# A change to a kernel

A Trainium2 kernel in raw Bass. Each change is traced through the code before it is run; then its result is given, and at the end why.

## The inputs

From the reference program:

~~~python
D_MODEL = 1024
BATCH = 1
SEQ = 256
DEPTH = 2
HEAD_DIM = 64
EPS = 1e-6
MLA_HEADS = 8
MLA_NOPE = 64
MLA_ROPE = 32
MLA_V = 64
Q_LORA = 384
KV_LORA = 256
ROPE_THETA = 10000.0
Q_BLOCK = 128
DIL_HEADS = 8
DIL_PATTERNS = ((128, 1), (512, 4), (2048, 16))
DIL_BLOCK = max(w // d for (w, d) in DIL_PATTERNS)
MOBA_HEADS = 16
MOBA_BLOCK = 256
MOBA_TOPK = 3
MOBA_QCHUNK = 16
D_FF = 4 * D_MODEL
PLE_DIM = 256
N_EVEN = (DEPTH + 1) // 2
N_ODD = DEPTH // 2
EVEN_IN = Q_LORA + KV_LORA + MLA_ROPE + 3 * DIL_HEADS * HEAD_DIM
EVEN_MIX = MLA_HEADS * MLA_V + DIL_HEADS * HEAD_DIM
ODD_MIX = MOBA_HEADS * HEAD_DIM
GRID_W = 64
CTX_LEN = 256
CONV_W = 1024
CONV_K = 3
N_HEADS = 8
N_KV_HEADS = 2
HEAD_DIM_2 = 128
GROUP = N_HEADS // N_KV_HEADS
ROPE_AXIS_DIM = HEAD_DIM_2 // 2
ROPE_PAIRS = ROPE_AXIS_DIM // 2
ATTN_SCALE = HEAD_DIM_2 ** -0.5
GLA_HEADS = 4
GLA_DK = D_MODEL // 2
GLA_DV = D_MODEL
GLA_DKH = GLA_DK // GLA_HEADS
GLA_DVH = GLA_DV // GLA_HEADS
GLA_RANK = 16
def setup_inputs(seed=0):
    out = dict(first_inputs(seed))
    for name, value in second_inputs(seed + 1).items():
        if name != "x":
            out[name + "_2"] = value
    return out
def setup_inputs(seed=0):
    import zlib
    import numpy as np
    out = dict(_drawn_inputs(seed))
    spreads = {}
    factors = {'e_cq_norm': 8.0,
     'e_ckv_norm': 5.026,
     'e_qn_nope': 8.0,
     'e_qn_rope': 8.0,
     'e_kn_nope': 8.0,
     'e_kn_rope': 8.0,
     'e_dil_qn': 5.114,
     'e_dil_kn': 5.759,
     'o_qn': 7.651,
     'o_kn': 5.922,
     'ple_norm': 6.004,
     'g_pre_2': 3.747,
     'g_post_2': 7.265,
     'q_norm_g_2': 200.0,
     'k_norm_g_2': 200.0,
     'b_decay_fwd_2': 64.0,
     'b_decay_bwd_2': 64.0,
     'gla_norm_g_2': 200.0,
     'b_gate_2': 8.0}
    for name, (base, spread) in spreads.items():
        noise = np.random.default_rng([zlib.crc32(name.encode()), seed]).standard_normal(out[name].shape)
        drawn = base * np.exp(spread * noise) if base else spread * noise
        out[name] = jnp.asarray(drawn.astype(out[name].dtype))
    for name, factor in factors.items():
        out[name] = (out[name] * factor).astype(out[name].dtype)
    return out
~~~

## The kernel

This version passes the check below. Parts that the changes do not touch are left out, as marked.

~~~python
from contextlib import ExitStack
import concourse.bass as bass
from concourse import mybir
F32 = mybir.dt.float32
F32R = mybir.dt.float32r
I32 = mybir.dt.int32
ALU = mybir.AluOpType
ACT = mybir.ActivationFunctionType
AX = mybir.AxisListType.X
P = 128
D = 1024
KC = D // P
S = 256
# ... lines 14 to 16 left out
BLK = 512
SLOTS = 4
# ... lines 19 to 23 left out
UNIT = 1024
STD = [(2, BLK)] * SLOTS
Q_LORA, KV_LORA, ROPE, NOPE, HD = 384, 256, 32, 64, 64
# ... lines 27 to 35 left out
class Tally:
    def __init__(self):
        self.base, self.i = {}, 0
    def now(self, sem):
        return self.base.get(sem.name, 0)
    def next(self, sem, n=1):
        self.base[sem.name] = self.base.get(sem.name, 0) + n
        return self.base[sem.name]
def layout(sizes):
    at, out = 0, {}
# ... lines 46 to 59 left out
def weight_plan(io):
    def std(w, row=lambda i: 0, col=lambda i: 0):
        return [(w, (lambda i, row=row, c=c: row(i) + 2 * c * P), col, 2, BLK) for c in range(SLOTS)]
# ... lines 63 to 66 left out
    def halves(w, order=(0, 1, 2, 3)):
# ... lines 68 to 76 left out
    for layer in range(2):
# ... lines 78 to 90 left out
AH, AKV, AD = 8, 2, 128
C_K = C_Q + AH * AD
C_V = C_K + AKV * AD
C_ZA = C_V + AKV * AD
GH, GDK, GDV, RANK = 4, 128, 256, 16
C_GQ = C_ZA + AH * AD
# ... lines 97 to 101 left out
ATTN_SCALE = AD ** -0.5
TOK = 2 * S
TT = TOK // P
# ... lines 105 to 110 stand in the diff
    def std(w, c0=0, per=0, width=BLK):
        return [(w, (lambda i, c=c: 2 * c * P), (lambda i: c0 + i * per), 2, width) for c in range(SLOTS)]
    def tall(w, c0):
        return (w, (lambda i: 0), (lambda i: c0), KC, P)
    def head(w, i):
        values = [(w, (lambda _, r=r: r * D // 2), (lambda _: C_GV + i * GDV), KC // 2, GDV) for r in range(2)]
        return [tall(w, C_GQ + i * GDK)] + values + [tall(w, C_ZG + i * P)]
    out = []
    for layer in range(2):
        w, n = io["w_in_2"][layer], layer
        def gated(name, b, br):
            return (f"{name}{n}", 1, [std(w, C_MG + b * D + half * BLK) for half in range(2)] + [std(br, half * BLK) for half in range(2)])
        out += [
            (f"gk{n}", 1, [std(w, C_GK)]), (f"gr{n}", 1, [std(w, C_R, width=P)]),
# ... lines 125 to 131 stand in the diff
            (f"out{n}", 1, [std(io["w_out_2"][layer], half * BLK) for half in range(2)]),
        ]
    return out
def sizes(quad):
    return [(k, w) for _, _, _, k, w in quad]
def mixer_kernel(nc, io, out):
    plan = weight_plan(io) + second_plan(io)
    quads = [(name, sizes(q)) for name, _, qs in plan for q in qs]
    with ExitStack() as ctx:
        def sb(name, shape, dt=F32):
            return ctx.enter_context(nc.sbuf_tensor(name, shape, dt))
        def sem(name):
            return ctx.enter_context(nc.semaphore(name))
        RAW = sb("RAW", [P, SLOTS, UNIT])
        WHI = sb("WHI", [P, SLOTS, UNIT], F32R)
        WLO = sb("WLO", [P, SLOTS, UNIT], F32R)
        ATH = sb("ATH", [P, KC, 2 * S], F32R)
        ATL = sb("ATL", [P, KC, 2 * S], F32R)
# ... lines 150 to 153 left out
        ARENA = sb("ARENA", [P, 19 * 1024])
        bank = [ctx.enter_context(nc.psum_tensor(f"bank{b}", [P, BLK], F32)) for b in range(8)]
        def col(name, i=0, rows=P):
            return COL[0:rows, COLS[name][0] + i:COLS[name][0] + i + 1]
        def cst(name):
            return CST[:, CONST[name][0]:CONST[name][0] + CONST[name][1]]
# ... lines 160 to 222 left out
        gemm_step = sem("gemm_step")
# ... lines 224 to 235 left out
        gated = sem("gated")
        zeroed = sem("zeroed")
        stored = sem("stored")
        BTH = sb("BTH", [P, KC, TOK], F32R)
        BTL = sb("BTL", [P, KC, TOK], F32R)
# ... lines 241 to 243 left out
        def at(base, n, pattern=None, **kw):
            a = ARENA[:, base:base + n]
            return a.rearrange(pattern, **kw) if pattern else a
# ... lines 247 to 272 left out
        MASK = at(6144, NMASK).bitcast(I32)
        WD = ARENA[0:2 * RANK + 1, 7168:8192].rearrange("p (d n) -> p d n", d=2)
        assert NMASK <= D
        Y = at(0, KC * TOK, "p (c n) -> p c n", c=KC)
        SIGZ = at(14336, KC * TOK)
        G = [at(base, 4 * TOK, "p (c n) -> p c n", c=4) for base in (10240, 4096)]
        WG = at(18944, TOK)
        ZRAW = [WG] + [a[:, i * TOK:(i + 1) * TOK] for a, i in ((GK, 0), (GK, 1), (GK, 2), (GQ, 0), (GQ, 1), (GQ, 2), (GK, 3))]
        GC = [P1.rearrange("p k d n -> p (k d) n"), G[1]]
        VA = at(4096, TT * AKV * AD, "p (t n) -> p t n", t=TT)
        K2 = at(5120, AKV * TOK, "p (k n) -> p k n", k=AKV)
        QG = at(10240, (AH + AKV) * TOK)
        KG = at(10240 + AH * TOK, AKV * TOK, "p (k n) -> p k n", k=AKV)
        SQQ = at(15360, AH * TOK)
        SQK = at(18432, AKV * TOK)
        DIAG = at(18432, AKV * TT * P, "p (k t n) -> p k t n", k=AKV, t=TT)
        QS = at(15360, 2 * TOK, "p (r n) -> p r n", r=2)
        PL = at(16384, 2 * NT * TOK, "p (r t n) -> p r t n", r=2, t=NT)
        PC = at(18432, 2 * NT * S, "p (r t n) -> p r t n", r=2, t=NT)
# ... lines 292 to 298 stand in the diff
        CV = at(14336, 4 * TOK, "p (c n) -> p c n", c=4)
        SIGC = at(16384, 4 * TOK)
        RSQ = STAT[:, 0:AH * TT + AKV * TT]
# ... lines 302 to 304 left out
        ctx_in, mask_in, wd_in = sem("ctx_in"), sem("mask_in"), sem("wd_in")
        ada_taken, x_ss, x_diag, x_turned, x_val, x_new = (sem(n) for n in ("ada_taken", "x_ss", "x_diag", "x_turned", "x_val", "x_new"))
        o_done, o_squared, g_bc, g_bcast = (sem(n) for n in ("o_done", "o_squared", "g_bc", "g_bcast"))
        sig_done, bt_ready, inputs_ready = sem("sig_done"), sem("bt_ready"), sem("inputs_ready")
# ... lines 309 to 315 stand in the diff
        out_rows = sem("out_rows")
        block = ctx.enter_context(nc.Block())
        @block.sync
        def _(sp):
            T = Tally()
            def load_modulation(layer, i, k):
                row, column = k % SLOTS * 2 * P, i * 2 * ADA_W + k // SLOTS * ADA_W
                src = io["w_ada_2"][layer][row:row + 2 * P, bass.ds(column, ADA_W)].rearrange("(c p) n -> p c n", p=P)
                sp.wait_ge(ada_used, T.next(ada_used))
                sp.dma_start(ADA[k % ADA_BUFS].rearrange("p (c n) -> p c n", c=2), src).then_inc(ada_landed[k % ADA_BUFS], 16)
            def load_quads(qs, i, modulation=None):
                for n, quad in enumerate(qs):
                    for slot, (w, row, column, k, width) in enumerate(quad):
# ... lines 329 to 334 left out
            for half in range(2):
                columns = slice(half * BLK, (half + 1) * BLK)
                sp.dma_start(h[:, :, columns], io["x"][0][:, columns].rearrange("(t p) n -> p t n", p=P)).then_inc(x_in[half], 16)
# ... lines 338 to 351 left out
        def _(pool):
            T = Tally()
            nc.gpsimd.memset(ZERO[:, :], 0.0).then_inc(zeroed, 1)
            def gla(layer):
                tq = TOK if layer == 0 else S
                steps = 4 + (len(LEVELS) - 1) * (tq // S) + 1
                for i in range(GH):
# ... lines 359 to 365 left out
                    pool.wait_ge(piece_out, (layer * (GH + 1) + i) * SLOTS + 1)
# ... lines 367 to 371 left out
        def _(act):
            T = Tally()
            act.dma_start(CST[:, 0:P], io["const"][:, 0:P]).then_inc(ident_in, 16)
            act.dma_start(COL[:, :], io["cols"]).then_inc(cols_in, 16)
            act.dma_start(FST[:, :], io["first"]).then_inc(first_in, 16)
            act.dma_start(POS[:, :], io["pos"]).then_inc(first_in, 16)
            act.dma_start(PIN[:, :, :], io["p"][0, 0].rearrange("(t p) n -> p t n", p=P)).then_inc(p_in, 16)
            act.dma_start(CST[:, P:NCONST], io["const"][:, P:NCONST]).then_inc(const_in, 16)
            def hi_unit(slot, k, width):
                act.wait_ge(raw_landed[slot], T.next(raw_landed[slot], 16))
                n = k * width
                nc.scalar.activation(WHI[:, slot, 0:n], RAW[:, slot, 0:n], ACT.Copy).then_inc(hi_split, 1)
            order = [q for _, q in quads] + [None]
            def segment(name, groups, work=lambda j, base: None, after={}):
                at = [n for n, _ in quads].index(name)
                n, qs = next((n, qs) for s, n, qs in plan if s == name)
                own = [q for q in quads if q[0] == name]
                nothing = lambda base: None
                def step(i, j, nxt):
                    base = T.now(gemm_step)
                    after.get((i, j, -1), nothing)(base)
                    for slot, (k, width) in enumerate(nxt or []):
                        if slot == SLOTS - 1:
                            work(j, base)
                        act.wait_ge(gemm_step, base + (slot + 1) * groups[j])
                        hi_unit(slot, k, width)
                        after.get((i, j, slot), nothing)(base)
                    if nxt is None:
                        work(j, base)
                    T.next(gemm_step, SLOTS * groups[j])
                for i in range(n):
                    T.i = i
                    for j in range(len(own)):
                        step(i, j, order[at] if j + 1 == len(own) and i + 1 < n else order[at + j + 1])
            def chunks_out(src, dst, gains=None):
                act.wait_ge(turned, T.next(turned))
                if gains is None:
                    nc.scalar.activation(dst, src[:, :].rearrange("p (c n) -> p c n", c=2), ACT.Copy).then_inc(chunk_val, 1)
# ... lines 410 to 425 left out
            def heads(pairs):
# ... lines 427 to 436 left out
                nc.scalar.activation(PIN.rearrange("p t n -> p (t n)"), bank[7][:, :], ACT.Copy).then_inc(p_val, 1)
# ... lines 438 to 464 left out
            def e_in_work(j, base):
                if j == 0:
# ... lines 467 to 469 left out
                    nc.scalar.activation(CTMP, COL[:, COLS["cond"][0]:COLS["cond"][0] + 2 * KC], ACT.Sigmoid).then_inc(cond_sig, 1)
# ... lines 471 to 492 left out
            for layer in range(2):
# ... lines 494 to 501 left out
                if layer == 0:
# ... lines 503 to 508 left out
                    act.dma_start(PIN[:, :, :], io["p"][1, 0].rearrange("(t p) n -> p t n", p=P)).then_inc(p_in, 16)
# ... lines 510 to 515 left out
                def relu(j, base):
                    if j < 2:
                        for c in range(4):
# ... lines 519 to 525 left out
                            nc.scalar.activation(ATH[:, 4 * j + c, S:2 * S], RELU[:, c, :], ACT.Square).then_inc(hid_ready, 1)
# ... lines 527 to 548 left out
                if layer:
                    act.wait_ge(ada_taken, 2)
                    act.drain()
                    act.dma_start(CTX, io["ctx_2"][0].rearrange("(t p) n -> p t n", p=P)).then_inc(ctx_in, 16)
                    act.dma_start(MASK, io["mask"]).then_inc(mask_in, 16)
# ... lines 554 to 560 left out
            def load_decay(layer):
                for d, name in enumerate(("fwd", "bwd")):
                    act.dma_start(WD[d * RANK:(d + 1) * RANK, d, :], io[f"w_decay_{name}_2"][layer]).then_inc(wd_in, 16)
                    act.dma_start(WD[2 * RANK:2 * RANK + 1, d, :], io[f"b_decay_{name}_2"][layer:layer + 1, :]).then_inc(wd_in, 16)
            act.wait_ge(inputs_ready, 1)
            load_decay(0)
            for layer in range(2):
                tq = TOK if layer == 0 else S
                nq = tq // P
                act.dma_start(TRIRAW, io["tri"]).then_inc(tri_in, 16)
# ... lines 571 to 573 left out
                nc.scalar.activation(TRI, TRIRAW, ACT.Copy).then_inc(tri_ready, 1)
                segment(f"gr{layer}", [1])
                def sigmoid_z(room, halves=2):
                    def work(j, base):
                        half = T.i if halves == 2 else 0
                        for c in range(4):
                            act.wait_ge(gemm_step, base + 4 * (SLOTS - 1) + c + 1)
                            nc.scalar.activation(room[:, bass.ds(half * 4 * TOK + c * TOK, tq)], bank[c][:, 0:tq], ACT.Sigmoid) \
                                .then_inc(sig_done, 1)
                    return work
                nb = tq // S
                def gla_abs(b0=2):
                    act.wait_ge(g_pre, T.next(g_pre))
                    nc.scalar.activation(LOGS[:, 0, :], bank[b0][:, :], ACT.Abs).then_inc(g_abs, 1)
                    act.wait_ge(g_min, T.next(g_min, 2) - 1)
                    nc.scalar.activation(LOGS[:, 1, :], bank[b0 + 1][:, :], ACT.Abs).then_inc(g_abs, 1)
# ... lines 590 to 625 left out
                def taken(q, u):
# ... lines 627 to 634 left out
                    nc.scalar.activation(dst, src, ACT.Copy, scale=scale).then_inc(piece_out, 1)
# ... lines 636 to 674 left out
                next_hi(GH, 1)
                gla_last(GH - 1)
                for u in (2, 3):
# ... lines 678 to 685 stand in the diff
                    nc.scalar.activation(SIGZ[:, z * TOK:z * TOK + tq], ZRAW[z][:, 0:tq], ACT.Sigmoid).then_inc(sig_done, 1)
                def sigmoid_g(b, rooms=G):
# ... lines 688 to 693 stand in the diff
                                nc.scalar.activation(rooms[j][:, c, 0:tq], bank[c][:, 0:tq], ACT.Sigmoid,
                                                     bias=col("b_gate_2", (layer * 3 + b) * KC + j * 4 + c)).then_inc(bank_free[c], 1)
                    return work
                segment(f"mgc{layer}", [4] * 4, sigmoid_g(2, GC))
                def square_heads(room, count, w):
                    def work(j, base):
                        block = j
                        for c in range(count):
                            act.wait_ge(gemm_step, base + count * (SLOTS - 1) + c + 1)
                            nc.scalar.activation(room[:, bass.ds(block * 4 * TOK + c * TOK, w)], bank[c][:, 0:w], ACT.Square).then_inc(a_sq, 1)
                    return work
                segment(f"k{layer}", [AKV], square_heads(SQK, AKV, TOK))
                segment(f"q{layer}", [4, 4], square_heads(SQQ, 4, tq))
# ... lines 707 to 715 left out
                def turned_out(r):
                    act.wait_ge(a_turned, T.next(a_turned))
                    for t in range(NT):
                        last = nc.scalar.activation(PLT[:, r, :, t * P:(t + 1) * P],
                                                    bank[3 * r + t][:, :].rearrange("p (s n) -> p s n", s=TT), ACT.Copy)
                    if nq > NT:
# ... lines 722 to 734 stand in the diff
                segment(f"conv{layer}", [4] * 4, conv_z)
                segment(f"mga{layer}", [4] * 4, sigmoid_g(0))
                tiles = [(1, 0), (1, 1), (0, 0), (0, 1)][4 - nq:]
# ... lines 738 to 742 left out
                def gate_rows(base):
                    for b in range(nq):
                        act.wait_ge(g_bc, T.next(g_bc))
                        nc.scalar.activation(GBC[:, b // 2, b % 2 * BLK:(b % 2 + 1) * BLK], bank[4 + b][:, :], ACT.Copy).then_inc(bank_free[4 + b], 1)
# ... lines 747 to 768 left out
        def _(dve):
# ... lines 770 to 774 left out
            def lo(count, between=lambda: None):
                for _ in range(count):
                    slot, n = next(weights, (None, 0))
                    if n:
                        dve.wait_ge(hi_split, T.next(hi_split))
                        V.tensor_tensor(WLO[:, slot, 0:n], RAW[:, slot, 0:n], WHI[:, slot, 0:n], ALU.subtract).then_inc(lo_split, 1)
                    between()
# ... lines 782 to 796 left out
            def chunks_split(val, c, tok):
# ... lines 798 to 801 left out
                V.tensor_tensor(ATL[:, c:c + n, tok:tok + S], val, ATH[:, c:c + n, tok:tok + S], ALU.subtract).then_inc(at_ready, 1)
# ... lines 803 to 881 left out
            def query_rope(t):
# ... lines 883 to 886 left out
                gain = fst("rope_gains")[:, 0:ROPE].rearrange("p (o n) -> p o n", o=1)
# ... lines 888 to 897 left out
            def stage_mla(STAGE, par, e):
# ... lines 899 to 903 left out
                V.tensor_tensor(STAGE[:, par, NT:2 * NT, 0:NOPE], KV[:, :, bass.ds(e * (NOPE + HD), NOPE)],
                                bc(r[:, :, bass.ds(e + 2 * HEADS_E, 1)], NOPE), ALU.mult).then_inc(staged, 1)
# ... lines 906 to 925 left out
            def stage_pair(pairs, stage1, i):
                stage, _, e, _ = pairs[i]
                for par in range(2):
                    stage([STAGE0, stage1][i % 2], par, e + par)
            def heads(pairs, stage1, between):
                n = len(pairs)
                for i in range(n + 1):
                    if i < n:
                        _, bias, e, _ = pairs[i]
# ... lines 935 to 941 left out
                    if i == 0:
# ... lines 943 to 946 left out
                        V.tensor_tensor(BTL[:, 0:2, 0:S], value, BTH[:, 0:2, 0:S], ALU.subtract).then_inc(p_ready, 1)
# ... lines 948 to 1097 left out
            def x_split(v):
                for g in range(KC // 2):
# ... lines 1100 to 1103 left out
                    V.tensor_tensor(ATL[to], val, ATH[to], ALU.subtract).then_inc(at_ready, 1)
# ... lines 1105 to 1108 left out
            for layer in range(2):
# ... lines 1110 to 1203 left out
                if layer:
                    drain().then_inc(x_diag, 1)
                    V.memset(WD, 0.0).then_inc(inputs_ready, 1)
# ... lines 1207 to 1228 left out
            def split(dst, val, done):
                hi, lo = dst
                drain()
                V.tensor_copy(hi, val)
                drain()
                return V.tensor_tensor(lo, val, hi, ALU.subtract).then_inc(done, 1)
# ... lines 1235 to 1248 left out
            for layer in range(2):
# ... lines 1250 to 1256 left out
                def gate_block(i, room, times):
                    def silu(n, c):
                        dve.wait_ge(sig_done, T.next(sig_done))
                        z = room[:, bass.ds(n * 4 * TOK + c * TOK, tq)] if n is not None else room[:, c * TOK:c * TOK + tq]
                        freed(V.tensor_tensor(z, z, bank[c][:, 0:tq], ALU.mult), c)
                    whole = room[:, 0:4 * TOK] if room is SIGC else room[:, bass.ds(i * 4 * TOK, 4 * TOK)]
                    groups(None if room is SIGC else i, silu)
                    drain()
                    w = whole.rearrange("p (c n) -> p c n", c=4)[:, :, 0:tq]
# ... lines 1266 to 1275 stand in the diff
                def gla_min(b0=2):
                    dve.wait_ge(g_pre, T.next(g_pre))
                    V.tensor_scalar(P1[:, 1, 1, :], bank[b0 + 1][:, :], 0.0, None, ALU.min).then_inc(g_min, 1)
                    dve.wait_ge(g_abs, T.next(g_abs, 2) - 1)
                    V.tensor_scalar(P1[:, 1, 0, :], bank[b0][:, :], 0.0, None, ALU.min).then_inc(g_min, 1)
# ... lines 1281 to 1294 left out
                def gla_level(n, i):
                    q, key = (a[:, bass.ds(i * TOK, tq)] for a in (GQ, GK))
                    if n == 0:
                        dve.wait_ge(piece_out, (layer * (GH + 1) + i) * SLOTS + 1)
# ... lines 1299 to 1312 left out
                def gla_place(m):
# ... lines 1314 to 1316 left out
                    mask = MASK[:, m * P:(m + 1) * P].rearrange("p (o n) -> p o n", o=1).to_broadcast([P, nq, P])
# ... lines 1318 to 1352 left out
                def gla_gains(i):
# ... lines 1354 to 1357 left out
                    last.then_inc(g_normed, 1)
# ... lines 1359 to 1422 left out
                def gate_z(i):
                    w = SIGZ[:, i * 4 * TOK:(i + 1) * 4 * TOK].rearrange("p (c n) -> p c n", c=4)[:, :, 0:tq]
                    for c in range(4):
                        dve.wait_ge(sig_done, T.next(sig_done))
                        V.tensor_tensor(w[:, c, :], w[:, c, :], ZRAW[4 * i + c][:, 0:tq], ALU.mult)
                        if c % 2:
                            lo(1)
                    drain()
                    gla_times(i, w)
                    lo(1)
# ... lines 1433 to 1442 stand in the diff
                            freed(V.tensor_tensor(WG[:, 0:tq], g, o, ALU.mult), c)
                            drain()
                            V.tensor_tensor(y, y, WG[:, 0:tq], ALU.add)
                            drain()
                    for n in range(2):
# ... lines 1448 to 1462 stand in the diff
                def gain(hd):
# ... lines 1464 to 1470 stand in the diff
                nstat = AH * nq + AKV * TT
                kstat = slice(AH * nq, nstat)
                both = lambda name: cst(name).rearrange("p (o n) -> p o n", o=1).to_broadcast([P, AKV, S])
                def query_in(n, c):
                    head_in(QG[:, n * 4 * TOK + c * TOK:n * 4 * TOK + c * TOK + tq], c, tq)
                def key_scales():
                    dve.wait_ge(a_sums, T.next(a_sums))
                    V.tensor_scalar(RSV[:, kstat], bank[4][:, kstat], 1.0 / AD, EPS, ALU.mult, ALU.add)
                    drain()
                    rsqrt(RSQ[:, kstat], RSV[:, kstat], RSW[:, kstat])
                    for kv in range(AKV):
                        for t in range(TT):
                            n = AH * nq + kv * TT + t
# ... lines 1484 to 1486 left out
                    V.tensor_tensor(ROTW, both("sin"), bank[5][:, :].rearrange("p (k n) -> p k n", k=AKV), ALU.mult)
# ... lines 1488 to 1527 left out
                def maxima(hd):
                    r = hd % 2
                    dve.wait_ge(a_score, T.next(a_score))
                    for t in range(nq):
                        sc = bank[3 * r + t][:, :] if t < NT else bank[3 * r + 2][:, (t - NT) * S:(t - NT + 1) * S]
                        V.tensor_reduce(NM[:, r, t:t + 1], sc, AX, ALU.max, negate=True)
                    V.tensor_copy(SCL[:, r, 0:nq], RSQ[:, bass.ds(hd * nq, nq)])
                    drain()
                    V.tensor_tensor(NM[:, r, 0:nq], NM[:, r, 0:nq], SCL[:, r, 0:nq], ALU.mult).then_inc(a_max, 1)
                def divide(r):
                    dve.wait_ge(a_exp, T.next(a_exp))
                    V.reciprocal(RD[:, r, 0:nq], DN[:, r, 0:nq])
                    drain()
                    for t in range(nq):
                        pr = PL[:, r, t, :] if t < NT else PC[:, r, t - NT, :]
                        last = V.tensor_scalar(pr, pr, RD[:, r, t:t + 1], None, ALU.mult)
                    last.then_inc(a_norm, 1)
                def stored(hd):
# ... lines 1546 to 1565 stand in the diff
                    groups(i, lambda n, c: freed(V.tensor_copy(AB[:, c, 0:tq], bank[c][:, 0:tq]), c))
                    groups(i, lambda n, c: freed(V.tensor_copy(AC[:, c, 0:tq], bank[c][:, 0:tq]), c))
                    drain()
                    groups(i, lambda n, c: freed(V.tensor_tensor(PX[:, c, 0:tq], AC[:, c, 0:tq], bank[c][:, 0:tq], ALU.mult), c))
                    drain()
                    def tap(k, c):
                        return COL[:, bass.ds(i * 4 + (COLS["conv_w_2"][0] + (layer * 3 + k) * KC + c), 1)]
# ... lines 1573 to 1623 left out
        def _(pe):
# ... lines 1625 to 1628 left out
            def product(o, ah, al, bh, bl, start, stop, free=False):
                mm(o, ah, bh, start=start, stop=False, skip_group_check=free)
                mm(o, ah, bl, start=False, stop=False, skip_group_check=free)
                return mm(o, al, bh, start=False, stop=stop, skip_group_check=free)
            def unit(slot, ready=None):
                pe.wait_ge(lo_split, T.next(lo_split) + SLOTS)
                if ready is not None:
                    pe.wait_ge(*ready)
# ... lines 1637 to 1689 left out
            def turn_first():
                pe.wait_ge(h_ready, T.next(h_ready))
                pe.wait_ge(chunk_val, T.now(turned))
# ... lines 1693 to 1696 left out
            def heads(pairs, stages, order):
# ... lines 1698 to 1707 left out
                ready = next_ready()
                ready = [ready[1], ready[1], ready[2], ready[3]]
                for par in range(2):
                    pe.wait_ge(bank_free[par], T.now(bank_free[par]) + 1)
                operands(0)
                pe.wait_ge(p_in, 16 * (layer + 1))
                pe.wait_ge(chunk_val, T.now(turned))
# ... lines 1715 to 1718 left out
                for par in range(2, 4):
                    pe.wait_ge(bank_free[par], T.now(bank_free[par]) + 1)
                for i in range(n + 1):
# ... lines 1722 to 1742 left out
                    if i > 0:
                        if i == 1:
                            pe.wait_ge(p_val, T.next(p_val))
                        _, value, e = pairs[i - 1]
# ... lines 1747 to 1760 left out
            ready = next_ready()
# ... lines 1762 to 1765 left out
            for layer in range(2):
                if layer == 0:
# ... lines 1768 to 1771 left out
                    pe.wait_ge(chunk_val, T.now(turned))
                    ready = next_ready()
# ... lines 1774 to 1782 left out
                    ready, turn_last = heads(dil + mla, [STAGE0, STAGE1[0]], (2, 3, 0, 1))
                else:
# ... lines 1785 to 1788 left out
                    ready, turn_last = heads(moba, [STAGE0, STAGE1[1]], (0, 1, 2, 3))
                first = [(at_ready, T.now(turned) + 1 + g + 1) for g in range(4)]
# ... lines 1791 to 1801 left out
                for i in range(FF_STEPS):
# ... lines 1803 to 1808 left out
                    for j in range(2):
                        ending = i == FF_STEPS - 1
                        if ending and j == 1:
                            ready = next_ready()
# ... lines 1813 to 1830 left out
                def turn_x(v):
                    pe.wait_ge(x_diag, T.next(x_diag))
                    for b in XBANKS[v]:
                        if b < 4:
                            pe.wait_ge(bank_free[b], T.now(bank_free[b]) + 1)
# ... lines 1836 to 1841 left out
                def turn_context():
                    pe.wait_ge(chunk_val, T.now(turned))
                    turn_x(1)
                rows_block(std_units, BLK, 2, ready=ready)
                if layer == 0:
                    ready = next_ready()
                rows_block(std_units, BLK, 0, after={0: turn_context} if layer else {2: turn_first})
            def cols_product(groups, rhs, width, b0=0, ready=None, wcols=BLK, after={}):
                rh, rl = rhs
                for slot in range(SLOTS):
                    unit(slot, ready and ready[slot])
                    for j in range(groups):
                        if slot == 0:
                            pe.wait_ge(bank_free[j], T.next(bank_free[j]))
                        for c in range(2):
                            w = slice(c * wcols + j * P, c * wcols + (j + 1) * P)
                            last = product(bank[j][:, 0:width], WHI[:, slot, w], WLO[:, slot, w], rh[:, 2 * slot + c, 0:width],
# ... lines 1859 to 1865 stand in the diff
                        if slot == 0:
                            pe.wait_ge(bank_free[t], T.next(bank_free[t]))
                        for c in range(2):
                            w, tk = slice(c * width, (c + 1) * width), slice(t * P, (t + 1) * P)
# ... lines 1870 to 1875 stand in the diff
            def keys_product(context, latent):
                pe.wait_ge(x_val, T.next(x_val, KC) - KC // 2)
                for slot in range(SLOTS):
                    unit(slot, context[slot])
                    for j, b in enumerate(XBANKS[1]):
                        if slot == 0:
                            pe.wait_ge(bank_free[b], T.next(bank_free[b]))
                        for c in range(2):
                            w = slice(c * BLK + j * P, c * BLK + (j + 1) * P)
                            product(bank[b][:, S:TOK], WHI[:, slot, w], WLO[:, slot, w], ATH[:, 2 * slot + c, S:TOK], ATL[:, 2 * slot + c, S:TOK],
# ... lines 1886 to 1932 left out
            for layer in range(2):
                tq = TOK if layer == 0 else S
                nq = tq // P
                AT, BT = (ATH, ATL), (BTH, BTL)
# ... lines 1937 to 1988 left out
                def gla_pair(i, p, *which):
                    for t in which:
# ... lines 1991 to 1993 left out
                        for d in range(2):
                            at0 = TRI_LEVEL + (2 * p + d) * 2 * P
                            columns = TRI[:, at0:at0 + 2 * P].rearrange("p (l k n) -> p l k n", l=2, k=2)
                            whole, first, apart = bank[t % 2][:, :], P // 2 * (1 - d), P // 2 * (1 + 2 * d)
# ... lines 1998 to 2043 left out
                def gla_inter(i):
                    pe.wait_ge(g_qb, T.next(g_qb))
                    if i:
                        pe.wait_ge(g_normed, T.next(g_normed))
# ... lines 2048 to 2067 left out
                for b in (2, 3):
                    pe.wait_ge(bank_free[b], T.now(bank_free[b]) + 1)
                columns(0, 0, 0)
                for b in bank_free:
                    pe.wait_ge(b, T.now(b) + 1)
# ... lines 2073 to 2084 left out
                for i in range(GH - 1):
# ... lines 2086 to 2094 left out
                    pe.wait_ge(g_min, 2 * (layer * GH + i + 2))
                    pe.wait_ge(g_abs, 2 * (layer * GH + i + 2))
# ... lines 2097 to 2147 left out
                pe.wait_ge(g_normed, T.next(g_normed))
                pe.wait_ge(*outside(GH, 3))
                def branch_ready():
                    first = T.next(bt_ready)
                    second = T.next(bt_ready)
                    return [(bt_ready, first)] * 2 + [(bt_ready, second)] * 2
                def gated(b):
                    for n in range(2):
                        cols_product(4, AT, tq)
                    for n in range(2):
                        cols_product(4, BT, tq, ready=b)
                gated(branch_ready())
                one_col = cst("ones")[:, 0:1]
                def rotated(o, q):
                    pe.wait_ge(a_gain, T.next(a_gain))
                    mm(o, cst("rot"), q, start=True, stop=True).then_inc(a_rot, 1)
                def key_sums():
                    pe.wait_ge(a_sq, T.next(a_sq, AKV))
# ... lines 2166 to 2169 left out
                def key_scales():
                    pe.wait_ge(a_diag, T.next(a_diag))
                    for kv in range(AKV):
                        for t in range(TT):
                            last = mm(bank[6 + kv][:, t * P:(t + 1) * P], cst("ones"), DIAG[:, kv, t, :], start=True, stop=True)
                    last.then_inc(a_bc, 1)
                def query_sums():
                    pe.wait_ge(a_sq, T.next(a_sq, AH))
                    for hd in range(AH):
                        for t in range(nq):
                            last = mm(bank[4][:, hd * nq + t:hd * nq + t + 1], SQQ[:, hd * TOK + t * P:hd * TOK + (t + 1) * P], one_col, start=True, stop=True)
                    last.then_inc(a_sums, 1)
                cols_product(AKV, AT, TOK, wcols=AKV * AD)
                cols_product(4, AT, tq)
# ... lines 2184 to 2191 stand in the diff
                    pe.wait_ge(a_q, T.next(a_q))
                    for t in range(nq):
                        q = QS[:, r, t * P:(t + 1) * P]
# ... lines 2195 to 2205 left out
                        for s in range(NT):
                            last = turn(bank[3 * r + 2][:, t * S + s * P:t * S + (s + 1) * P], PC[:, r, t, s * P:(s + 1) * P], ident)
                    last.then_inc(a_turned, 1)
# ... lines 2209 to 2216 stand in the diff
                        for s in range(NT):
                            last = mm(bank[6][:, S:TOK], v[NT + s], PCT[:, r, s, :], start=s == 0, stop=s == NT - 1)
                    last.then_inc(a_out, 1)
# ... lines 2220 to 2233 stand in the diff
                        cols_product(4, AT, tq)
                gated(branch_ready())
                ready = [(bt_ready, T.next(bt_ready)) for s in range(SLOTS)]
                out_products(layer, nq, ready)
# ... lines 2238 to 2273 left out
    half = ROPE // 2
# ... lines 2275 to 2284 left out
def level_sums():
    import numpy as np
    s, t = np.arange(P)[:, None], np.arange(P)[None, :]
    def within(n, d, strict):
        order = (s < t if strict else s <= t) if d == 0 else (s > t if strict else s >= t)
# ... lines 2290 to 2306 left out
    for name, (at, n) in COLS.items():
# ... lines 2308 to 2312 left out
    at = FIRST["rope_gains"][0]
# ... lines 2314 to 2317 left out
def kernel(**inputs):
# ... lines 2319 to 2324 left out
    io = {name: nc.dram_tensor("in_" + name, a.shape, _mybir.dt.from_np(a.dtype), kind="ExternalInput").ap()
# ... lines 2326 to 2330 left out
~~~

## The check

Each version is built for the chip and then run in the instruction-level simulator with its race detector on. The run must end, and the outputs must be finite and agree with the reference within bounds. A version can fail by a data race, a semaphore race, a deadlock, NaN or inf, wrong values, a read of memory that it has not written, or a refusal by the build. The simulator fills memory that was never written with NaN and refuses most reads of bytes that still belong to an earlier tile.

## Change 1, to the kernel above

~~~diff
--- before.py
+++ after.py
@@ -105,6 +105,8 @@
 LEVELS = [P >> (n + 1) for n in range(7)]
 TILES = {0: [2, 3, 0, 1], 1: [3, 2, 1, 0]}
 NMASK = (1 + len(LEVELS)) * P
+GATE_HALVES = {0: [(1, 0), (1, 1)], 1: [(2, 1)], 2: [(3, 0)], 3: [(3, 1)], 4: [(4, 0)], 5: [(4, 1)], 6: [(5, 0)], 7: [(5, 1)], 8: [(6, 0), (6, 1)]}
+GATE_DONE = {0: [1], 1: [2], 2: [], 3: [3], 4: [], 5: [4], 6: [], 7: [5], 8: [6, 7]}
 TRI_TILE, TRI_LEVEL, TRI_LAST = 0, 4 * P, 4 * P + 2 * P * (len(LEVELS) - 1)
 NTRI = TRI_LAST + P
 def second_plan(io):
@@ -125,7 +127,7 @@
             (f"gh{n}", 1, [head(w, i) for i in range(GH)] + [[tall(w, C_ZG + (GH + u) * P) for u in range(SLOTS)]]),
             gated("mgc", 2, io["w_br_gla_2"][layer]),
             (f"k{n}", 1, [std(w, C_K, width=AKV * AD)]), (f"q{n}", 1, [std(w, C_Q + half * BLK) for half in range(2)]),
-            (f"v{n}", 1, [std(w, C_V, width=AKV * AD)]), (f"za{n}", 2, [std(w, C_ZA, BLK)]),
+            (f"v{n}", 1, [std(w, C_V, width=AKV * AD)]), (f"za{n}", 1, [[tall(w, C_ZA + (4 * q + u) * P) for u in range(SLOTS)] for q in range(2)]),
             gated("mgb", 1, io["w_br_attn_2"][layer]),
             (f"conv{n}", 2, [std(w, c, BLK) for c in (C_CONV_B, C_CONV_C, C_CONV_X, C_CONV_Z)]),
             gated("mga", 0, io["w_br_conv_2"][layer]),
@@ -292,7 +294,9 @@
         PLT = at(16384, 2 * TT * S, "p (r s n) -> p r s n", r=2, s=TT)
         PCT = at(18432, 2 * NT * S, "p (r s n) -> p r s n", r=2, s=NT)
         ROTW = SPARE[:, :].rearrange("p (r n) -> p r n", r=2)
-        SIGA = at(15360, KC * TOK)
+        ZA = [at(a, TOK) for a in [6144 + u * TOK for u in range(4)] + [10240 + (AH + u) * TOK for u in range(2)] + [16384, 16384 + TOK]]
+        SIGA = [at(a, 4 * TOK, "p (c n) -> p c n", c=4) for a in (17408, 4096)]
+        GA = [at(a, 4 * TOK, "p (c n) -> p c n", c=4) for a in (10240, 12288)]
         AB = at(4096, 4 * TOK, "p (c n) -> p c n", c=4)
         AC = at(10240, 4 * TOK, "p (c n) -> p c n", c=4)
         PX = at(12288, 4 * TOK, "p (c n) -> p c n", c=4)
@@ -309,7 +313,7 @@
         tri_in, tri_ready = sem("tri_in"), sem("tri_ready")
         g_pre, g_logs, g_la, g_qb, g_kc, g_diff, g_exp = (sem(n) for n in ("g_pre", "g_logs", "g_la", "g_qb", "g_kc", "g_diff", "g_exp"))
         g_keys, g_kturned, g_kready, g_pair, g_level = (sem(n) for n in ("g_keys", "g_kturned", "g_kready", "g_pair", "g_level"))
-        g_min, g_abs, g_normed, piece_out = sem("g_min"), sem("g_abs"), sem("g_normed"), sem("piece_out")
+        g_min, g_abs, g_normed, piece_out, z_out = (sem(n) for n in ("g_min", "g_abs", "g_normed", "piece_out", "z_out"))
         g_outer, g_state, g_att, g_out, g_rows, g_turned = (sem(n) for n in ("g_outer", "g_state", "g_att", "g_out", "g_rows", "g_turned"))
         a_sq, a_sums, a_stored, a_diag, a_bc, a_gain, a_rot, a_q, a_score = (sem(n) for n in ("a_sq", "a_sums", "a_stored", "a_diag", "a_bc", "a_gain", "a_rot", "a_q", "a_score"))
         a_max, a_exp, a_norm, a_turned, a_pt, a_out = (sem(n) for n in ("a_max", "a_exp", "a_norm", "a_turned", "a_pt", "a_out"))
@@ -678,8 +682,6 @@
                     taken(GH, u)
                     next_hi(GH, u)
                 T.next(gemm_step, (GH + 1) * SLOTS)
-                if layer == 0:
-                    load_decay(1)
                 act.wait_ge(g_turned, (layer + 1) * GH * 2)
                 act.drain()
                 for z in range(KC):
@@ -688,6 +690,12 @@
                     def work(j, base):
                         if j == 1 and b == 2:
                             act.wait_ge(bt_ready, layer * 10 + 2)
+                        if j < 2 and b == 1:
+                            act.wait_ge(bt_ready, layer * 10 + 3 + j)
+                        if j == 0 and b == 1 and layer == 0:
+                            act.wait_ge(inputs_ready, 2)
+                            load_decay(1)
+                            act.dma_start(MASK, io["mask"]).then_inc(mask_in, 16)
                         if j < 2:
                             for c in range(4):
                                 act.wait_ge(gemm_step, base + 4 * (SLOTS - 1) + c + 1)
@@ -722,13 +730,24 @@
                         last = nc.scalar.activation(PCT[:, r, :, :].rearrange("p s (t n) -> p s t n", t=NT),
                                                     bank[3 * r + 2][:, :].rearrange("p (t s n) -> p s t n", t=NT, s=NT), ACT.Copy)
                     last.then_inc(a_pt, 1)
+                pieces_a = [n for n, _ in quads].index(f"za{layer}")
+                steps1 = T.now(gemm_step)
+                def gate_taken(u):
+                    act.wait_ge(gemm_step, steps1 + u + 1)
+                    nc.scalar.activation(ZA[u][:, 0:tq], bank[7][:, 0:tq], ACT.Copy).then_inc(z_out, 1)
+                    hi_unit(u % SLOTS, *order[pieces_a + u // SLOTS + 1][u % SLOTS])
+                gate_taken(0)
                 for n in range(AH + 1):
                     if n:
                         turned_out((n - 1) % 2)
                     if n < AH:
                         exps_of(n % 2)
-                segment(f"za{layer}", [4], sigmoid_z(SIGA))
-                segment(f"mgb{layer}", [4] * 4, sigmoid_g(1))
+                    for u in GATE_DONE[n]:
+                        gate_taken(u)
+                T.next(gemm_step, 2 * SLOTS)
+                for u in range(KC):
+                    nc.scalar.activation(SIGA[u // 4][:, u % 4, 0:tq], ZA[u][:, 0:tq], ACT.Sigmoid).then_inc(sig_done, 1)
+                segment(f"mgb{layer}", [4] * 4, sigmoid_g(1, GA))
                 def conv_z(j, base):
                     if j == 3:
                         sigmoid_z(SIGC, 1)(j, base)
@@ -1266,10 +1285,7 @@
                     times(w)
                     split((BTH[:, bass.ds(i * 4, 4), 0:tq], BTL[:, bass.ds(i * 4, 4), 0:tq]), w, bt_ready)
                     drain()
-                def gate_blocks(room, times):
-                    for i in range(2):
-                        gate_block(i, room, lambda w: times(i, w))
-                dve.wait_ge(mask_in, 16)
+                dve.wait_ge(mask_in, 16 * (layer + 1))
                 drain()
                 nb = tq // S
                 orders = [TILES[d] for d in range(2)]
@@ -1433,10 +1449,25 @@
                     split((BTH[:, 4 * i:4 * i + 4, 0:tq], BTL[:, 4 * i:4 * i + 4, 0:tq]), w, bt_ready)
                     lo(1)
                     drain()
-                def gated(first, then=lambda n: None):
+                def gate_a(i):
+                    w = SIGA[i][:, :, 0:tq]
+                    for c in range(4):
+                        dve.wait_ge(sig_done, T.next(sig_done))
+                        V.tensor_tensor(w[:, c, :], w[:, c, :], ZA[4 * i + c][:, 0:tq], ALU.mult)
+                        if c % 2:
+                            lo(1)
+                    drain()
+                    V.tensor_tensor(w, w, QG[:, i * 4 * TOK:(i + 1) * 4 * TOK].rearrange("p (c n) -> p c n", c=4)[:, :, 0:tq], ALU.mult)
+                    lo(1)
+                    split((BTH[:, 4 * i:4 * i + 4, 0:tq], BTL[:, 4 * i:4 * i + 4, 0:tq]), w, bt_ready)
+                    if layer == 0 and i == 0:
+                        V.memset(WD, 0.0).then_inc(inputs_ready, 1)
+                    lo(1)
+                    drain()
+                def gated(first, then=lambda n: None, rooms=G, gate=None):
                     def branch(n, c):
                         dve.wait_ge(bank_free[c], T.now(bank_free[c]) + 1)
-                        y, o, g = Y[:, n * 4 + c, 0:tq], bank[c][:, 0:tq], (GC if first else G)[n][:, c, 0:tq]
+                        y, o, g = Y[:, n * 4 + c, 0:tq], bank[c][:, 0:tq], rooms[n][:, c, 0:tq]
                         if first:
                             freed(V.tensor_tensor(y, g, o, ALU.mult), c)
                         else:
@@ -1448,15 +1479,15 @@
                         for c in range(4):
                             T.next(bank_free[c])
                         T.next(gemm_step, 4 * SLOTS)
-                        if first:
-                            gate_z(n)
+                        if gate:
+                            gate(n)
                         else:
                             lo(SLOTS)
                     for n in range(2):
                         groups(n, branch)
                         then(n)
                     drain()
-                gated(True)
+                gated(True, rooms=GC, gate=gate_z)
                 def head_in(dst, c, w):
                     dve.wait_ge(a_sq, T.next(a_sq))
                     freed(V.tensor_copy(dst, bank[c][:, 0:w]), c)
@@ -1464,7 +1495,7 @@
                     V.tensor_scalar(QS[:, hd % 2, 0:tq], QG[:, bass.ds(hd * TOK, tq)], col("q_norm_g_2", layer), None, ALU.mult).then_inc(a_gain, 1)
                 def rotate(r):
                     dve.wait_ge(a_rot, T.next(a_rot))
-                    V.tensor_tensor(ROTW[:, r, :], cst("sin"), bank[7][:, 0:S], ALU.mult)
+                    V.tensor_tensor(ROTW[:, r, :], cst("sin"), bank[6][:, 0:S], ALU.mult)
                     V.tensor_tensor(QS[:, r, 0:S], QS[:, r, 0:S], cst("cos"), ALU.mult)
                     drain()
                     V.tensor_tensor(QS[:, r, 0:S], QS[:, r, 0:S], ROTW[:, r, :], ALU.add).then_inc(a_q, 1)
@@ -1546,20 +1577,22 @@
                     dve.wait_ge(a_out, T.next(a_out))
                     V.tensor_copy(QG[:, bass.ds(hd * TOK, tq)], bank[6][:, 0:tq]).then_inc(a_stored, 1)
                 for n in range(AH + 2):
-                    if n + 1 < AH:
-                        gain(n + 1)
-                    if 1 <= n <= AH:
-                        divide((n - 1) % 2)
-                    if n < AH:
-                        maxima(n)
                     if n >= 2:
                         stored(n - 2)
                     if n + 1 < AH:
+                        gain(n + 1)
+                    if n < AH:
+                        maxima(n)
+                    if n + 1 < AH:
                         rotate((n + 1) % 2)
-                drain()
-                gate_blocks(SIGA, lambda i, w: V.tensor_tensor(
-                    w, w, QG[:, bass.ds(i * 4 * TOK, 4 * TOK)].rearrange("p (c n) -> p c n", c=4)[:, :, 0:tq], ALU.mult))
-                gated(False)
+                    if n in (0, 1, 2, 4, 6, 8):
+                        lo(1)
+                    if n < AH:
+                        divide(n % 2)
+                lo(2)
+                T.next(gemm_step, 2 * SLOTS)
+                drain()
+                gated(False, rooms=GA, gate=gate_a)
                 def tokens(a):
                     return a.rearrange("p (s n) -> p s n", n=S)
                 for i in range(2):
@@ -1859,7 +1892,7 @@
                                            rl[:, 2 * slot + c, 0:width], slot == 0 and c == 0, slot == SLOTS - 1 and c == 1)
                         last.then_inc(gemm_step, 1)
                     after.get(slot, lambda: None)()
-            def rows_product(width, ready=None):
+            def rows_product(width, ready=None, after={}):
                 for slot in range(SLOTS):
                     unit(slot, ready and ready[slot])
                     for t in range(TT):
@@ -1870,6 +1903,8 @@
                             last = product(bank[t][:, 0:width], ATH[:, 2 * slot + c, tk], ATL[:, 2 * slot + c, tk],
                                            WHI[:, slot, w], WLO[:, slot, w], slot == 0 and c == 0, slot == SLOTS - 1 and c == 1)
                         last.then_inc(gemm_step, 1)
+                    if slot in after:
+                        after[slot]()
             def loop_blocks(n, body):
                 for _ in range(n):
                     body()
@@ -2184,8 +2219,20 @@
                 key_sums()
                 cols_product(4, AT, tq, after={2: key_scales})
                 query_sums()
-                rows_product(AKV * AD)
-                rotated(bank[7][:, 0:S], QS[:, 0, 0:S])
+                rows_product(AKV * AD, after={1: lambda: rotated(bank[6][:, 0:S], QS[:, 0, 0:S])})
+                def gate_unit(u, half):
+                    slot = u % SLOTS
+                    if half == 0:
+                        unit(slot)
+                        if layer or u:
+                            pe.wait_ge(z_out, layer * KC + u)
+                    for c in range(4 * half, 4 * half + 4):
+                        w = slice(c * P, (c + 1) * P)
+                        last = product(bank[7][:, 0:tq], WHI[:, slot, w], WLO[:, slot, w], ATH[:, c, 0:tq], ATL[:, c, 0:tq], c == 0, c == KC - 1)
+                    if half:
+                        last.then_inc(gemm_step, 1)
+                gate_unit(0, 0)
+                gate_unit(0, 1)
                 for b in bank_free[0:TT]:
                     pe.wait_ge(b, T.now(b) + 1)
                 def scores(r, kv):
@@ -2209,8 +2256,9 @@
                 def values(hd, kv):
                     r, v = hd % 2, [VA[:, s, kv * AD:(kv + 1) * AD] for s in range(TT)]
                     pe.wait_ge(a_pt, T.next(a_pt))
-                    if hd:
-                        pe.wait_ge(a_stored, T.next(a_stored))
+                    pe.wait_ge(a_q, layer * AH + min(hd + 3, AH))
+                    if hd >= AH - 2:
+                        pe.wait_ge(a_stored, layer * AH + hd)
                     for s in range(TT):
                         last = mm(bank[6][:, 0:S], v[s], PLT[:, r, s, :], start=s == 0, stop=s == TT - 1)
                     if nq > NT:
@@ -2220,14 +2268,20 @@
                 for n in range(AH + 1):
                     if n < AH:
                         scores(n % 2, n * AKV // AH)
+                    if n == 1:
+                        gate_unit(2, 0)
                     if n:
                         turn_probs((n - 1) % 2)
                     if n + 1 < AH:
-                        rotated(bank[7][:, 0:S], QS[:, (n + 1) % 2, 0:S])
+                        if n >= 2:
+                            pe.wait_ge(a_stored, layer * AH + n - 1)
+                        rotated(bank[6][:, 0:S], QS[:, (n + 1) % 2, 0:S])
+                    for u, half in GATE_HALVES[n]:
+                        gate_unit(u, half)
                     if n:
                         values(n - 1, (n - 1) * AKV // AH)
-                pe.wait_ge(a_stored, T.next(a_stored))
-                loop_blocks(2, lambda: cols_product(4, AT, tq))
+                gate_unit(7, 0)
+                gate_unit(7, 1)
                 gated(branch_ready())
                 for _ in range(2):
                     for _ in range(4):
~~~

### Trace

1. The hunks in order.
 - GATE_HALVES and GATE_DONE: schedules for eight gate pieces.
 - Plan: `za` becomes two quads of `tall` units (KC x P = 1024).
 - Arena: ZA (eight 512-wide rooms), SIGA (17408, 4096), GA (10240, 12288).
 - Semaphore `z_out` is new.
 - ACT: `load_decay(1)` moves into `sigmoid_g(1)` with a MASK reload and waits on `bt_ready` and `inputs_ready`. `gate_taken` copies bank 7 to ZA, then eight sigmoids write SIGA.
 - DVE: `mask_in` target 16*(layer+1), `gate_a`, `gated` with rooms, `rotate` reads bank 6, loop reordered with `lo` calls.
 - PE: `rows_product` gets `after`; `gate_unit` uses bank 7; `values` and `rotated` get absolute waits on `a_q` and `a_stored`.

2. Arena addresses. ZA[0..3] is 6144..8192, over MASK (6144..7168) and WD (7168..8192). ZA[4..5] is 14336..15360, the old KG. ZA[6..7] is 16384..17408, PLT r=0. SIGA[0] is 17408..19456, exactly the end of 19*1024. SIGA[1] is 4096..6144, VA and K2. GA is 10240..14336, the eight heads of QG.

3. Does ZA[6] overwrite PLT r=0 while it is read? The last reader is `values(6)` in PE trip 7. `gate_taken(6)` waits `steps1 + 7`, given by unit 6 in PE trip 8. The Trainium skill says matmuls start and complete in program order, so `values(6)` is over. SIGA is written after `steps1 + 8`; unit 7 is issued after `values(7)`, which closes PLT r=1, PCT, VA and K2.

4. Weights. `gate_taken(u)` splits `order[pieces_a + u//4 + 1][u%4]`: u=0..3 is za quad 1, u=4..7 is mgb quad 0. DVE runs `lo` at n = 0, 1, 2, 4, 6, 8 and then `lo(2)`, eight in all. The ACT trips giving those highs are: before the loop, 0, 1, 3, 5, 7, 8, 8. Each is reachable before its `lo`. PE needs the low of unit 4 at trip 4 (DVE trip 0), unit 5 at trip 6 (DVE 1), unit 6 at trip 8 (DVE 2), unit 7 at the end (DVE 4). No cycle appears.

5. Bank 7. `gate_unit(u,0)` waits `z_out >= layer*8 + u`, so the previous copy has left the bank. Unit 2 in PE trip 1 needs `z_out` 2, from `gate_taken(1)` at ACT trip 0 after `exps_of(0)`; that needs `scores(0)` and unit 1, both PE trip 0. Unit 6 at trip 8 needs 6, from ACT trip 7, after unit 5 closed in PE trip 7. Layer 1 unit 0 waits for 8.

6. Bank 6. First trip: `rotated(1)` follows `scores(0)`, hence `a_q` 1. PE trip 1: `values(0)` waits `a_q >= 3`, so rotate(2) has read the bank. Trip 2: `rotated(3)` waits `a_stored >= 1`; DVE does `stored(0)` at the head of n=2, after `values(0)`. Last trips: `values(6)` waits 6 and `values(7)` waits 7, given at the heads of DVE n=7 and n=8. The removed final `a_stored` wait left `stored(7)`; the next bank 6 use is behind `bt_ready`, later on DVE. Closed.

7. Can the reordered DVE loop lock? At n, `rotate(n+1)` needs `rotated(n+1)`, behind `turn_probs(n-1)`, which needs `divide(n-1)`, now done at the tail of n-1. `divide(n)` needs `exps_of(n)`, behind `turned_out(n-1)` in ACT trip n. All are available. `rotated` of head 0 now sits after slot 1 of `rows_product`; whether `gain(0)` precedes the value copy on DVE is in left-out lines.

8. `sigmoid_g(1)`: does ACT wait on `bt_ready` for work needing its own high split? For j=0 the highs of slots 0..2 are issued before `work`. `gate_a(0)` uses three `lo` before `split`, then memsets WD, then takes its fourth `lo`. So `bt_ready` 3 and `inputs_ready` 2 arrive without slot 3. GA[0] overwrites QG heads 0..3 only after gate 0 read them; j=1 mirrors this with 4.

9. MASK and WD reload. `gate_a(0)` reads ZA[0..3], drains, and later memsets WD with `inputs_ready`. ACT waits 2 before issuing the DMAs. `mask_in` reaches 32 and layer 1 waits 32. Closed.

10. Counters. PE drops two `bank_free` per bank and DVE drops the same number of frees. `gemm_step` advances eight on ACT, DVE and PE; `sig_done` stays eight. `values(7)` waited `a_pt`, so banks 0 to 3 were read before the mgb products.

11. The ACT sigmoids read what ACT itself wrote: `nc.scalar.activation(ZA[u][:, 0:tq], bank[7]...)` and later `nc.scalar.activation(SIGA[u // 4]..., ZA[u]...)`. What orders the write before the read? For u=0..6, PE unit u+1 waits `z_out` at u+1 and `gate_taken(u+1)` waits on that unit's `gemm_step`, a round trip through PE.

12. For u=7 no later PE unit waits on `z_out` 8 before the sigmoids. After the copy come `hi_unit`, waiting only `raw_landed` for a load unrelated to ZA[7], and seven sigmoids. ACT has neither a wait on `z_out` nor an `act.drain()`. The sibling path has `act.wait_ge(g_turned, ...)` and `act.drain()` between ZRAW copies and their sigmoids. The Trainium skill's Vector page warns that same-engine read-after-write is not safe by issue order, with a ScalarE accumulator case read stale; it also says one intervening DVE op removed the measured staleness. Eight instructions lie between here, so the value would likely be right, but no semaphore or drain orders the pair for a detector.

13. Weighing. Banks, weights, waits and rooms close. The one unclosed access is ZA[7], written and read by ACT with nothing ordering completion, met on every schedule in layer 0. A hang at the early `rotated` is possible but rests on left-out lines. The forecast is a data race on ZA[7], with doubt about whether in-order issue at that distance is accepted.

Verdict before the run: it fails with a data race (chance of passing: 42 in 100).

### Result

The version failed with a data race.

~~~text
RaceCondition: Single-core race (core 0)
READ(ARENA) without proper synchronization with prior op WRITE(ARENA) which is Activation instruction #976, but this READ is only synchronized with Activation instructions through #974.
Prior Instruction I-3342 : ACT Activation wait:S[gemm_step]>=736 out=[dt.float32@ARENA_set+16896:[[19456, 128], [1, 512]]] in=[dt.float32@bank7_set:[[512, 128], [1, 512]], 0, 1, 0] func=ActivationFunctionType.Copy  update:S[z_out]++1
Current Instruction I-3352 : ACT Activation out=[dt.float32@ARENA_set+5632:[[19456, 128], [1, 512]]] in=[dt.float32@ARENA_set+16896:[[19456, 128], [1, 512]], 0, 1, 0] func=ActivationFunctionType.Sigmoid  update:S[sig_done]++1
~~~

## Trying a fix

Step 12 found this fault. The prior write at `ARENA_set+16896` is `ZA[7]`, copied from bank 7 as Activation #976; the sigmoid reading it writes 5632, which is `SIGA[1]` chunk 3. Synchronization reaches only #974. A wait for the eighth `z_out` of the layer before the sigmoids supplies the missing order.

~~~diff
--- before.py
+++ after.py
@@ -746,4 +746,5 @@
                         gate_taken(u)
                 T.next(gemm_step, 2 * SLOTS)
+                act.wait_ge(z_out, (layer + 1) * KC)
                 for u in range(KC):
                     nc.scalar.activation(SIGA[u // 4][:, u % 4, 0:tq], ZA[u][:, 0:tq], ACT.Sigmoid).then_inc(sig_done, 1)
~~~

Each layer gives `z_out` eight increments, all issued by ACT before the new wait, so targets 8 and 16 are reachable without another engine and cannot deadlock. The last increment comes with completion of the `ZA[7]` copy, which orders its read; earlier rooms were already ordered through PE. No space is added. The remaining risk is a hidden fault after the first sigmoids, in the MASK and WD reloads, the gates or layer 1, whose traced counts agree. Chance of passing: 83 in 100.

The patched version passed the check.

The message shows the gap in layer 0, where the rows are 512 wide; by the code, the last copy of layer 1 had the same gap. The pass bears out that the wait closes it and shows no further fault; the patched version was not run on a chip. The wait cures the fault. Before u = 7 alone it would do. "reachable without another engine" is false: each copy first waits for PE's `gemm_step`; the new wait merely adds no further dependence.

## Why change 1 failed

The deciding rule comes from the message: issue order between ScalarE activations does not count as synchronization. The Vector page of the Trainium skill says the same of a same-engine read-after-write. Before the change `sigmoid_z` read the bank directly, behind a `gemm_step` wait, so no ACT copy stood in between.

On a chip harm is unlikely (not run): the ScalarE page gives about 93 ns of overlap between back-to-back ACTIVATEs, and eight instructions lie between. No page measures this exact case.

The trace in hindsight. Steps 11 and 12 decided it, and both hold. Step 7 left the early `rotated` open because of left-out lines; the patched version differs by one wait and passes, so neither a hang nor another fault the check can see stands there. Step 13's doubt about the distance of eight instructions is settled for the checker: distance is no ordering.

To carry over. When copies by one engine are later read by the same engine, check the last copy separately: earlier ones may be ordered by a round trip through another engine's semaphores, while the last has none unless a drain follows, or a wait that cannot pass before that copy completes. A wait on something else, such as `raw_landed` here, does not order it.
